# A change to a kernel

A Trainium2 kernel in Tile. Each change is traced through the code before it is run; then its result is given, and at the end why.

## The inputs

From the reference program:

~~~python
D_MODEL = 1024
BATCH = 1
SEQ = 256
DEPTH = 2
N_MIXERS = 2
N_CONV_LAYERS = (DEPTH + 1) // 2
N_ATTN_LAYERS = DEPTH // 2
N_HEADS = 16
HEAD_DIM = D_MODEL // N_HEADS
MOBA_BLOCK = 256
MOBA_TOP_K = 3
Q_CHUNK = 64
CONV_WIDTH = 31
D_FF = 4 * D_MODEL
N_MOD = 6
EPS = 1e-6
kernel_name = "hybrid_conv_moba_adaln_trunk"
_drawn_inputs = setup_inputs
def setup_inputs(seed: int = 0) -> dict:
    key = jax.random.key(seed)
    ks = iter(jax.random.split(key, 32))
    nrm = lambda shape, s: jax.random.normal(next(ks), shape, jnp.float32) * s
    D = D_MODEL
    return {
        "x": nrm((BATCH, SEQ, D), 1.0),
        "c": nrm((BATCH, D), 1.0),
        "ada_w": nrm((DEPTH, D, N_MOD * D), 0.5 * D ** -0.5),
        "ada_b": nrm((DEPTH, N_MOD * D), 0.02),
        "mix_norm_g": 1.0 + nrm((DEPTH, D), 0.1),
        "mlp_norm_g": 1.0 + nrm((DEPTH, D), 0.1),
        "conv_w_in": nrm((N_CONV_LAYERS, D, 2 * D), D ** -0.5),
        "conv_b_in": nrm((N_CONV_LAYERS, 2 * D), 0.02),
        "conv_dw": nrm((N_CONV_LAYERS, CONV_WIDTH, D), CONV_WIDTH ** -0.5),
        "conv_dw_b": nrm((N_CONV_LAYERS, D), 0.02),
        "conv_ln_g": 1.0 + nrm((N_CONV_LAYERS, D), 0.1),
        "conv_ln_b": nrm((N_CONV_LAYERS, D), 0.02),
        "conv_w_out": nrm((N_CONV_LAYERS, D, D), D ** -0.5),
        "conv_b_out": nrm((N_CONV_LAYERS, D), 0.02),
        "attn_w_qkv": nrm((N_ATTN_LAYERS, D, 3 * D), D ** -0.5),
        "attn_q_norm_g": 1.0 + nrm((N_ATTN_LAYERS, HEAD_DIM), 0.1),
        "attn_k_norm_g": 1.0 + nrm((N_ATTN_LAYERS, HEAD_DIM), 0.1),
        "attn_w_o": nrm((N_ATTN_LAYERS, D, D), D ** -0.5),
        "mlp_w1": nrm((DEPTH, D, D_FF), D ** -0.5),
        "mlp_w2": nrm((DEPTH, D_FF, D), D_FF ** -0.5),
    }
def setup_inputs(seed=0):
    import zlib
    import numpy as np
    out = dict(_drawn_inputs(seed))
    spreads = {}
    factors = {'conv_b_in': 8.0,
     'conv_dw_b': 7.632,
     'conv_ln_b': 8.0,
     'conv_b_out': 8.0,
     'attn_q_norm_g': 8.0,
     'attn_k_norm_g': 6.435}
    for name, (base, spread) in spreads.items():
        noise = np.random.default_rng([zlib.crc32(name.encode()), seed]).standard_normal(out[name].shape)
        drawn = base * np.exp(spread * noise) if base else spread * noise
        out[name] = __import__('jax').numpy.asarray(drawn.astype(out[name].dtype))
    for name, factor in factors.items():
        out[name] = (out[name] * factor).astype(out[name].dtype)
    return out
~~~

## The kernel

This version passes the check below. Parts that the changes do not touch are left out, as marked.

~~~python
from contextlib import ExitStack
import concourse.bass as bass
import concourse.tile as tile
from concourse import mybir
from concourse.masks import make_identity
from concourse._compat import with_exitstack
F32 = mybir.dt.float32
F32R = mybir.dt.float32r
I32 = mybir.dt.int32
AF = mybir.ActivationFunctionType
OP = mybir.AluOpType
AX = mybir.AxisListType
P = 128
S = 256
D = 1024
KT = D // P
FF = 4096
H = 16
DH = 64
TAPS = 31
EPS = 1e-6
NE = S + 2
PE_CONV = (2, 3, 4, 5, 6, 7)
DVE_CONV = (0, 1)
@with_exitstack
def trunk(ctx, tc, x, c, ada_w, ada_b, mix_g, mlp_g, w_in, b_in, dw, dw_b, ln_g, ln_b, w_out, b_out,
          w_qkv, qn_g, kn_g, w_o, w1, w2, out):
    nc = tc.nc
    sy, act, dve, pool, pe = nc.sync, nc.scalar, nc.vector, nc.gpsimd, nc.tensor
    ctx.enter_context(tc.manual_schedule(engines={mybir.EngineType.PE}))
    const = ctx.enter_context(tc.tile_pool(name="const", bufs=1))
    wp = ctx.enter_context(tc.tile_pool(name="wp", bufs=3))
    work = ctx.enter_context(tc.tile_pool(name="work", bufs=3))
    small = ctx.enter_context(tc.tile_pool(name="small", bufs=4))
    mmp = ctx.enter_context(tc.tile_pool(name="mmp", bufs=4, space=bass.MemoryType.PSUM))
    axp = ctx.enter_context(tc.tile_pool(name="axp", bufs=3, space=bass.MemoryType.PSUM))
    dram = ctx.enter_context(tc.tile_pool(name="dram", bufs=6, space=bass.MemoryType.DRAM))
    def aux(name):
        return axp.tile([P, 512], F32, name=name, tag="ax")
    def held(name):
        return axp.tile([P, 512], F32, name=name, tag="a1", bufs=1)
    def mm_bank(name):
        return mmp.tile([P, 512], F32, name=name, tag="mm")
# ... lines 44 to 46 left out
    def at(d, f):
        later.append((clock[0] + d, f))
# ... lines 49 to 61 left out
    cp = cctx.enter_context(tc.tile_pool(name="conv", bufs=1))
    sp = cctx.enter_context(tc.tile_pool(name="start", bufs=1))
    kctx = ExitStack()
    kp_ = kctx.enter_context(tc.tile_pool(name="keep", bufs=4))
    ident = const.tile([P, P], F32, name="ident")
    make_identity(nc, ident)
# ... lines 68 to 70 left out
    def stage(name, parts, eng):
        rows = sp.tile([P, P], F32, name=name + "r")
# ... lines 73 to 82 left out
    def stage_t(name, rows):
        n = rows.shape[0]
        ps = aux("vt")
        pe.transpose(ps[:, :n], rows, ident[:n, :n])
        cols[name] = const.tile([P, n], F32, name=name)
        dve.tensor_copy(cols[name], ps[:, :n])
    def V(name, i=0, n=1):
# ... lines 90 to 96 stand in the diff
    dve.memset(warm, 0.0)
    act.activation(warm, warm, AF.Sigmoid)
    rows_b = stage("vb", [("mix", v128(mix_g), 16), ("adab", v128(ada_b), 96)], act)
# ... lines 100 to 111 stand in the diff
    pool.memset(onesD, 1.0 / D)
    hsel = const.tile([P, 32], F32, name="hsel")
    pool.memset(hsel, 0.0)
    for h in range(2):
        pool.memset(hsel[h * DH:(h + 1) * DH, h:h + 1], 1.0 / DH)
    xT = const.tile([P, KT, S], F32, name="xT")
    xh = const.tile([P, KT, NE], F32R, name="xh")
    xl = const.tile([P, KT, NE], F32R, name="xl")
    pool.memset(xh[:, :, S:].bitcast(F32), 0.0)
    pool.memset(xl[:, :, S:].bitcast(F32), 0.0)
    rs_ext = const.tile([P, NE], F32, name="rs_ext")
    pool.memset(rs_ext, 1.0)
    mod = const.tile([P, 2, 6, KT], F32, name="mod")
    gm = const.tile([P, 2, 2, KT], F32, name="gm")
    ones32 = const.tile([P, 32], F32, name="ones32")
# ... lines 127 to 132 stand in the diff
        i = small.tile([P, 16], I32, name="rsq_i", tag="rsq_i")[:, :n]
        dve.tensor_scalar(i, v.bitcast(I32), 1, None, op0=OP.logical_shift_right)
        dve.tensor_scalar(y.bitcast(I32), i, -1.0, float(0x5F3759DF), op0=OP.mult, op1=OP.add)
        for _ in range(3):
            dve.tensor_mul(t, y, y)
            dve.scalar_tensor_tensor(t, t, -0.5, v, op0=OP.mult, op1=OP.mult)
            dve.scalar_tensor_tensor(y, t, 1.5, y, op0=OP.add, op1=OP.mult)
        return y
    def raw():
        return wp.tile([P, 2048], F32, name="raw", bufs=5)
    def load(src):
        r = raw()
        sy.dma_start(r, src)
        return r
    def split(r, pool_kt=3, parts=1):
        wh = wp.tile([P, 2048], F32R, name="wh")
        wl = wp.tile([P, 2048], F32R, name="wl")
        n = 2048 // parts
        for a in range(0, 2048, n):
            act.copy(wh[:, a:a + n], r[:, a:a + n])
            m = a + n - 256 * pool_kt
            dve.tensor_sub(wl[:, a:m], r[:, a:m], wh[:, a:m].bitcast(F32))
            if pool_kt:
                pool.tensor_tensor(wl[:, m:a + n], r[:, m:a + n], wh[:, m:a + n].bitcast(F32), op=OP.subtract)
        return wh, wl
    def kmajor(src):
        return src.rearrange("(k p) n -> p k n", p=P)
    def mm3(ps, wh, wl, ah, al, start, stop, **kw):
        pe.matmul(ps, wh, ah, start=start, stop=False, **kw)
        pe.matmul(ps, wh, al, start=False, stop=False, **kw)
        pe.matmul(ps, wl, ah, start=False, stop=stop, **kw)
        tick()
# ... lines 165 to 175 left out
    def ada_q(l, v, q, r):
        r = r.rearrange("p (k n) -> p k n", k=KT)
        ps = aux("ada")
        for k in range(KT):
            g = k % 4
            pe.matmul(ps[32 * g:32 * g + 32, 0:256], cond[:, k, :], r[:, k, :], start=(k < 4), stop=(k >= 4),
                      tile_position=(0, 32 * g), skip_group_check=True)
        rs = work.tile([P, 256], F32, name="ada_s", bufs=2)
        act.copy(rs, ps[:, :256])
        def fin():
            pc = aux("adac")
# ... lines 187 to 190 left out
    def gemv4(ps, vec32, r, first, last):
        for g in range(4):
            pe.matmul(ps[32 * g:32 * g + 32, 0:256], vec32, r[:, 256 * g:256 * g + 256], start=first, stop=last,
                      tile_position=(0, 32 * g), skip_group_check=True)
    def gemv4_copy(ps):
        rs = work.tile([P, 256], F32, name="ada_s", bufs=2)
        act.copy(rs, ps[:, :256])
        return rs
    def gemv4_cols(rs):
        pc = aux("adac")
        for i in range(2):
            pe.matmul(pc[:, 4 * i:4 * i + 4], rs[:, i * P:(i + 1) * P], sel4, start=True, stop=True)
        return pc[:, :8].rearrange("p (i g) -> p g i", i=2)
    def colsum(vec, put, d=16):
        ps = aux("cs")
        for g in range(4):
            pe.matmul(ps[32 * g:32 * g + 32, 0:256], ones32, vec[:, 256 * g:256 * g + 256], start=True, stop=True,
                      tile_position=(0, 32 * g), skip_group_check=True)
        rs = gemv4_copy(ps)
        at(d, lambda: put(gemv4_cols(rs)))
    ada_ps = {}
    def ada_load(l, v, kp):
        return load(kmajor(ada_w[l, 2 * kp * P:(2 * kp + 2) * P, v * D:(v + 1) * D]))
    def ada_pe(l, v, kp, r, bank=held):
        if kp == 0:
            ada_ps[l, v] = bank("ada")
        for j in range(2):
            gemv4(ada_ps[l, v], cond[:, 2 * kp + j, :], r[:, 1024 * j:1024 * j + 1024],
                  kp == 0 and j == 0, kp == 3 and j == 1)
# ... lines 220 to 226 stand in the diff
        for c0 in (0, 512):
            a = ada_ps[l, v][:, c0:c0 + 512]
            for j in range(2):
                k = 2 * kp + j
                w = r[:, 1024 * j + c0:1024 * j + c0 + 512]
                if k == 0:
                    dve.tensor_scalar(a, w, cond[:, k, 0:1], None, op0=OP.mult)
                else:
                    dve.scalar_tensor_tensor(a, w, cond[:, k, 0:1], a, op0=OP.mult, op1=OP.add)
# ... lines 236 to 264 stand in the diff
        for j in range(4):
            sy.dma_start(Dr[32 * j:32 * j + (8 if j < 3 else 7), :], dw[0, j::4, :])
        dwr = sp.tile([TAPS, len(DVE_CONV), P], F32, name="dwr")
        pool.dma_start(dwr, dw[0].rearrange("t (i p) -> t i p", p=P)[:, :len(DVE_CONV), :])
        return Dr, dwr
    def conv_consts(Dr, dwr):
        T = work.tile([P, D], F32, name="Tq", tag="ada_a", bufs=2)
        dve.transpose(T, Dr)
        dve.tensor_copy(dq.rearrange("p a (g q) -> p (a g) q", g=4), T.rearrange("p (n q) -> p n q", q=32)[:, :, :8])
        ps = aux("dwp")
        for i in DVE_CONV:
            pe.transpose(ps[:, TAPS * i:TAPS * (i + 1)], dwr[:, i, :], ident[:TAPS, :TAPS])
        n = len(DVE_CONV)
        dve.tensor_copy(dwT.rearrange("p a b -> p (a b)"), ps[:, :n * TAPS])
    UT = {}
    def glu(i, psa, psg, ba, bg):
        sg = cp.tile([P, S], F32, name="sg", bufs=3)
        act.activation(sg, psg, AF.Sigmoid, bias=bg)
        UT[i] = cp.tile([P, 288], F32, **({"name": "u", "bufs": 3} if i in PE_CONV else {"name": f"u{i}"}))
# ... lines 284 to 315 stand in the diff
        if t == 0:
            dve.tensor_scalar(v, u[:, 0:S], dwT[:, i, 0:1], V("dw_b", i), op0=OP.mult, op1=OP.add)
        else:
            dve.scalar_tensor_tensor(v, u[:, t:t + S], dwT[:, i, t:t + 1], v, op0=OP.mult, op1=OP.add)
    def load_q(v, q):
        return load(kmajor(ada_w[0, :, v * D + q * 256:v * D + (q + 1) * 256]))
    def load_in(kp, hf):
        r = kp_.tile([P, 2048], F32, name="keep") if hf == 0 else raw()
        for j in range(2):
            sy.dma_start(r[:, 1024 * j:1024 * j + 1024].rearrange("p (a n) -> p a n", a=2),
# ... lines 326 to 337 stand in the diff
    def in_mm(kp, wh, wl, outs):
        ns = (0, 4, 1, 5, 2, 6, 3, 7)
        order = [(n, j) for n in ns for j in range(2)] if kp == 3 else [(n, j) for j in range(2) for n in ns]
        for m, (n, j) in enumerate(order):
            i = 2 * kp + j
            o = 1024 * j + n * P
            mm3(outs[n], wh[:, o:o + P], wl[:, o:o + P], xh[:, i, :S], xl[:, i, :S],
                start=(i == 0 and n % 2 == 0), stop=(i == KT - 1), skip_group_check=True)
            if m % 2 == 1:
                aside(1)
    banks = [mm_bank("ci") for _ in range(4)]
# ... lines 349 to 364 stand in the diff
            fin()
            for i in (2 * q, 2 * q + 1):
                put_h1(i)
        at(3, go)
    shw = cp.tile([P, D], F32, name="shw")
    def shift_h(q):
        fin = ada_q(0, 0, q, rq[0, q])
        def go():
            fin()
            for i in (2 * q, 2 * q + 1):
                put_h2(i)
            for c0 in (0, 512):
                a = shw[:, c0:c0 + 512]
                for j in range(2):
                    k = 2 * q + j
                    w = keep[q][:, 1024 * j + c0:1024 * j + c0 + 512]
                    m = mod[:, 0, 0, k:k + 1]
                    if k == 0:
                        dve.tensor_scalar(a, w, m, None, op0=OP.mult)
                    else:
                        dve.scalar_tensor_tensor(a, w, m, a, op0=OP.mult, op1=OP.add)
        at(3, go)
    lw = None
    for kp in range(4):
        if kp < 3:
# ... lines 390 to 413 stand in the diff
    bias0 = const.tile([P, 2, 4], F32, name="bias0")
    vT, box = {}, {}
    def shares(pc):
        for a in range(2):
            dve.tensor_add(bias0[:, a].rearrange("p (a b) -> p a b", a=2), pc[:, 2 * a:2 * a + 2],
                           V("b_in", 8 * a, 4).rearrange("p (a b) -> p a b", a=2))
        kctx.close()
        vp = box["vp"] = cctx.enter_context(tc.tile_pool(name="convw", bufs=1))
        vt = vp.tile([P, KT, S], F32, name="vT")
        for i in range(KT):
            vT[i] = vt[:, i, :]
        for i in (0, 1, 2, 3):
            glu(i, ev[:, i, :], ev[:, 4 + i, :], bias0[:, 0, i:i + 1], bias0[:, 1, i:i + 1])
# ... lines 427 to 435 stand in the diff
        if kp == 0:
# ... lines 437 to 442 stand in the diff
    r = {}
    for kp in range(4):
        r[2, kp] = ada_load(0, 2, kp)
    wo.append(split(w_out_load(2), 5))
    fin = {}
    def ada0(v, kp):
# ... lines 449 to 523 stand in the diff
        gb = small.tile([P, KT], F32, name="gb")
        dve.tensor_mul(gb, mod[:, 0, 2, :], V("b_out", 0, 8))
        for i in range(KT):
# ... lines 527 to 536 stand in the diff
        else:
            q = work.tile([P, S], F32, name="nsq")
            act.activation(q, xT[:, i, :], AF.Square)
            (pool if i < 6 else dve).tensor_tensor(acc, acc, q, op=OP.add)
        g = gm[:, l, m, i:i + 1]
        act.activation(xh[:, i, :S], xT[:, i, :], AF.Copy, scale=g)
        dve.scalar_tensor_tensor(xl[:, i, :S], xT[:, i, :], g, xh[:, i, :S].bitcast(F32), op0=OP.mult, op1=OP.subtract)
    def norm_shift(l, v):
        sh = mod[:, l, v, :]
        act.copy(xh[:, :, S], sh)
        dve.tensor_sub(xl[:, :, S], sh, xh[:, :, S].bitcast(F32))
    def norm_scale(acc):
        box = []
        def sums():
            ps = aux("nss")
            for t in range(2):
                pe.matmul(ps[:, t:t + 1], acc[:, t * P:(t + 1) * P], onesD, start=True, stop=True)
            v = small.tile([P, 2], F32, name="nv")
            dve.tensor_scalar(v, ps[:, :2], EPS, None, op0=OP.add)
            box.append(rsqrt(v, 2))
        def spread():
            ps = aux("nrs")
            for t in range(2):
                pe.transpose(ps[:, t * P:(t + 1) * P], box[0][:, t:t + 1].to_broadcast([P, P]), ident)
            dve.tensor_copy(rs_ext[:, :S], ps[:, :S])
        at(14, sums)
        at(34, spread)
    def kouter(src, ah, al, gate, l, m, ready=()):
        banks = [mm_bank("ko") for _ in range(4)]
        o8 = [b[:, j * S:(j + 1) * S] for b in banks for j in range(2)]
        for kp in range(4):
            wh, wl = ready[kp] if kp < len(ready) else split(load(kmajor(src[2 * kp * P:(2 * kp + 2) * P, :])))
# ... lines 569 to 571 left out
            for n, j in nj:
                i = 2 * kp + j
                o = 1024 * j + n * P
                mm3(o8[n], wh[:, o:o + P], wl[:, o:o + P], ah[:, i, :], al[:, i, :],
                    start=(i == 0 and n % 2 == 0), stop=(i == KT - 1), skip_group_check=True)
        acc = work.tile([P, S], F32, name="acc", bufs=2)
        norm_shift(l, 3)
        for n in range(KT):
            dve.scalar_tensor_tensor(xT[:, n, :], o8[n], gate[:, n:n + 1], xT[:, n, :], op0=OP.mult, op1=OP.add)
            norm_prep(l, m, n, acc)
        norm_scale(acc)
    kouter(w_out[0], yh, yl, mod[:, 0, 2, :], 0, 1, wo)
    cctx.close()
    def evict(ps, t):
        dve.tensor_mul(t, ps[:, :NE], rs_ext)
# ... lines 587 to 598 stand in the diff
            o = 256 * k
            mm3(p5[:, :NE], wh[:, o:o + P], wl[:, o:o + P], xh[:, k, :], xl[:, k, :], start=(k == 0), stop=(k == KT - 1))
        for f in range(4):
            finish(ps[f], f)
        finish(p5, 4)
        return w5
    def mlp(l, slots):
# ... lines 606 to 608 left out
        with tc.tile_pool(name=f"mlp{l}", bufs=1) as mp:
            sh = mp.tile([P, FF // P, S], F32R, name="sh")
            sl = mp.tile([P, FF // P, S], F32R, name="sl")
            def finish(ps, f):
                t = mp.tile([P, NE], F32, name="tx", bufs=3)
                evict(ps, t)
                s = mp.tile([P, S], F32, name="s2", bufs=4)
                act.activation(s, t[:, :S], AF.Relu, bias=t[:, S:S + 1])
                act.activation(s, s, AF.Square)
                dve.tensor_copy(sh[:, f, :], s)
                dve.tensor_sub(sl[:, f, :], s, sh[:, f, :].bitcast(F32))
            def w1_split(b):
                return split(load(kmajor(w1[l, :, b * 256:(b + 1) * 256])), 5 if l == 0 else 4)
# ... lines 622 to 624 left out
            for b in range(2, FF // 256):
                wh, wl = w1_split(b) if b > 2 else w5
# ... lines 627 to 635 left out
            def put_out(n):
                po = aux("ot")
# ... lines 638 to 645 left out
            for b in range(D // 256):
                ps = [mm_bank("m2") for _ in range(2)]
                for kc in range(4):
                    wh, wl = split(load(kmajor(w2[l, kc * D:(kc + 1) * D, b * 256:(b + 1) * 256])), 5 if l == 0 else 4)
# ... lines 650 to 671 left out
    slots = [[] for _ in range(32)]
    for half, vs in enumerate(seq):
        fs = [lambda l=l, v=v, q=q: ada_dve(l, v, q) for l, v in vs for q in range(4)]
        for n, f in enumerate(fs):
            slots[(1 if half == 0 else 15) + n * 15 // len(fs)].append(f)
    mlp(0, slots)
    with tc.tile_pool(name="attn", bufs=1) as ap:
# ... lines 679 to 682 left out
        for a, w, base in ((0, 128, 0), (128, 256, 128)):
            pool.affine_select(dist[:, a:a + w], dist[:, a:a + w], pattern=[[-1, w]], base=base, channel_multiplier=1,
                               compare_op=OP.is_ge, fill=-1e30)
        slopes = ap.tile([P, H], F32, name="slopes")
        for h in range(H):
            pool.memset(slopes[:, h:h + 1], 2.0 ** (-8.0 * (h + 1) / H))
        oh = ap.tile([P, KT, S], F32R, name="oh")
        ol = ap.tile([P, KT, S], F32R, name="ol")
        qt = (slice(0, 128), slice(128, 384))
# ... lines 692 to 698 stand in the diff
                self.k = [ap.tile([P, S], F32, name="k", bufs=4) for _ in range(2)]
                st = aux("st")
                for z, dst in ((0, self.q), (1, self.k)):
                    for j in range(2):
                        t = tx[z, j]
                        sq = ap.tile([P, S], F32, name="asq", bufs=4)
                        act.activation(sq, t[:, :S], AF.Square, bias=t[:, S:S + 1])
                        g = 2 * z + j
                        pe.matmul(st[32 * g:32 * g + 32, :S], hsel, sq, start=True, stop=True,
                                  tile_position=(0, 32 * g), skip_group_check=True)
                        dve.tensor_scalar(dst[j], t[:, :S], t[:, S:S + 1], None, op0=OP.add)
                self.sr = ap.tile([P, S], F32, name="sr", bufs=2)
                act.copy(self.sr, st[:, :S])
            def norms(self):
                st = aux("stt")
                for tt in range(2):
                    pe.transpose(st[:, tt * P:(tt + 1) * P], self.sr[:, tt * P:(tt + 1) * P], ident)
                vs = small.tile([P, 16], F32, name="vs")
                dve.tensor_scalar(vs.rearrange("p (g t h) -> p t g h", g=4, t=2),
                                  st[:, :S].rearrange("p (t g h) -> p t g h", t=2, g=4)[:, :, :, 0:2], EPS, None,
                                  op0=OP.add)
                self.r = rsqrt(vs, 16)
                self.rb = ap.tile([P, 8, DH], F32, name="rb", bufs=2)
                dve.tensor_copy(self.rb, self.r[:, 8:16, None].to_broadcast([P, 8, DH]))
            def values(self):
# ... lines 724 to 730 left out
                self.vt = ap.tile([P, 4, P], F32, name="vt", bufs=2)
                act.copy(self.vt.rearrange("p a b -> p (a b)"), pvt)
            def keys(self):
# ... lines 734 to 740 left out
            def scores(self, j):
                hd = 4 * self.b + 2 * j
                bias = ap.tile([P, 2, 384], F32, name="bias", bufs=2)
                ss = [aux("ss") for _ in range(2)]
                q, k = self.q[j], self.k[j]
                for tt in range(2):
                    for h in range(2):
                        hs = slice(h * DH, (h + 1) * DH)
                        pe.matmul(ss[h][:, qt[tt]], q[hs, tt * P:(tt + 1) * P], k[hs, 0:(tt + 1) * P],
                                  start=(tt == 0), stop=(tt == 1), skip_group_check=True)
                p = self.p[j] = ap.tile([P, 2, 384], F32, name="p", bufs=2)
                mx = small.tile([P, 4], F32, name="mx")
                sm = small.tile([P, 4], F32, name="sm")
                for h in range(2):
                    pool.tensor_tensor(bias[:, h], dist, slopes[:, hd + h:hd + h + 1].to_broadcast([P, 384]), op=OP.mult)
                    for tt in range(2):
                        o = 4 * j + 2 * tt + h
                        dve.scalar_tensor_tensor(p[:, h, qt[tt]], ss[h][:, qt[tt]], self.r[:, o:o + 1],
                                                 bias[:, h, qt[tt]], op0=OP.mult, op1=OP.add)
                for tt in range(2):
                    dve.tensor_reduce(mx[:, 2 * tt:2 * tt + 2], p[:, :, qt[tt]], axis=AX.X, op=OP.max, negate=True)
                    for h in range(2):
                        o = 2 * tt + h
                        act.activation(p[:, h, qt[tt]], p[:, h, qt[tt]], AF.Exp, bias=mx[:, o:o + 1],
                                       accum_out=sm[:, o:o + 1])
                dve.reciprocal(sm, sm)
                for h in range(2):
                    for tt in range(2):
                        o = 2 * tt + h
                        dve.tensor_scalar(p[:, h, qt[tt]], p[:, h, qt[tt]], sm[:, o:o + 1], None, op0=OP.mult)
            def turn(self, j):
                self.pT[j] = ap.tile([P, 2, 384], F32, name="pT", bufs=2)
                for h in range(2):
                    pt = aux("pt")
                    for n in range(3):
# ... lines 776 to 789 stand in the diff
                dve.tensor_sub(ol[:, i, :], ps, oh[:, i, :].bitcast(F32))
        for b in range(4):
            hb = Heads(b)
            def take(ps, n):
                t = hb.tx[n // 2, n % 2] = ap.tile([P, NE], F32, name="tqkv", bufs=8)
                evict(ps, t)
            def qkv_split(z):
                return split(load(kmajor(w_qkv[0, :, z * D + b * 256:z * D + (b + 1) * 256])), 5)
            if b == 0:
                w5 = four(qkv_split, "qkv", take)
            for z in range(2 if b == 0 else 0, 3):
# ... lines 801 to 814 stand in the diff
                        o = 256 * k + P * j
                        mm3(ps[:, :NE], wh[:, o:o + P], wl[:, o:o + P], xh[:, k, :], xl[:, k, :],
# ... lines 817 to 823 stand in the diff
_OUTS = [((1, 256, 1024), "float32")]
def kernel(**inputs):
    import numpy as np
    import concourse.bacc as bacc
    from concourse.bass_utils import run_bass_kernel_spmd
# ... lines 829 to 834 left out
    for i, (shape, dtype) in enumerate(_OUTS):
# ... lines 836 to 840 left out
~~~

## The check

Each version is built for the chip and then run in the instruction-level simulator with its race detector on. The run must end, and the outputs must be finite and agree with the reference within bounds. A version can fail by a data race, a semaphore race, a deadlock, NaN or inf, wrong values, a read of memory that it has not written, or a refusal by the build. The simulator fills memory that was never written with NaN and refuses most reads of bytes that still belong to an earlier tile. Tile gives a tile its slot at its first write; tiles of one tag take their slots in the order in which the code first writes them, while other ready work may be reordered; a deadlock over slots is found when the kernel is built.

## Change 1, to the kernel above

~~~diff
--- before.py
+++ after.py
@@ -90,7 +90,7 @@
         t, at_ = VEC[name]
         return cols[t][:, at_ + i:at_ + i + n]
     rows_a = stage("va", [("c", v128(c), 8)], sy)
-    xt = sp.tile([P, 2 * 1136], F32, name="xt", tag="xt")[:, :2 * D].rearrange("p (t d) -> p t d", t=2)
+    xt = sp.tile([P, 2 * 1152], F32, name="xt", tag="xt")[:, :2 * D].rearrange("p (t d) -> p t d", t=2)
     for t in range(2):
         sy.dma_start(xt[:, t], x[0, t * P:(t + 1) * P, :])
     warm = small.tile([P, 1], F32, name="warm")
@@ -100,12 +100,12 @@
     cond = const.tile([P, KT, 32], F32, name="cond")
     dve.memset(cond, 0.0)
     stage_t("va", rows_a)
-    stage_t("vb", rows_b)
     csig = small.tile([P, KT], F32, name="csig")
     act.activation(csig, V("c", 0, KT), AF.Sigmoid)
     dve.tensor_mul(cond[:, :, 0], V("c", 0, KT), csig)
-    ones4 = const.tile([P, P], F32, name="ones4")
-    pool.memset(ones4, 1.0 / 512)
+    stage_t("vb", rows_b)
+    ones2 = const.tile([P, P], F32, name="ones2")
+    pool.memset(ones2, 1.0 / S)
     ones1 = const.tile([P, 1], F32, name="ones1")
     pool.memset(ones1, 1.0)
     onesD = const.tile([P, 1], F32, name="onesD")
@@ -127,6 +127,7 @@
     pool.memset(ones32, 1.0)
     sel4 = const.tile([P, 4], F32, name="sel4")
     sel = const.tile([P, 32], F32, name="sel")
+    pool.tensor_copy(sel4, ident[:, 0:P:32])
     def rsqrt(v, n):
         y = small.tile([P, 16], F32, name="rsq_y", tag="rsq_y")[:, :n]
         t = small.tile([P, 16], F32, name="rsq_t", tag="rsq_t")[:, :n]
@@ -220,7 +221,7 @@
         if kp == 3:
             rs = gemv4_copy(ada_ps[l, v])
             return lambda: ada_store(l, v, 0, KT, gemv4_cols(rs))
-    def ada_dve(l, v, kp):
+    def ada_dve(l, v, kp, d=32):
         r = ada_load(l, v, kp)
         if kp == 0:
             ada_ps[l, v] = work.tile([P, D], F32, name="ada_a", bufs=2)
@@ -236,29 +237,34 @@
         def fin():
             colsum(ada_ps[l, v], lambda ps: ada_store(l, v, 0, KT, ps))
         if kp == 3:
-            at(32, fin)
-    xg = cp.tile([P, 2 * 1136], F32, name="xg")
+            at(d, fin)
+    xg = cp.tile([P, 2 * 1152], F32, name="xg")
     xnT = xg[:, :KT * S].rearrange("p (k s) -> p k s", k=KT)
     dq = cp.tile([P, KT, 32], F32, name="dq")
     dwT = cp.tile([P, len(DVE_CONV), TAPS], F32, name="dwT")
     def start_x():
+        for t in range(2):
+            for i in range(0, KT, 4):
+                ps = aux("xtp")
+                for j in range(4):
+                    pe.transpose(ps[:, j * P:(j + 1) * P], xt[:, t, (i + j) * P:(i + j + 1) * P], ident)
+                (act.copy if i else dve.tensor_copy)(xT[:, i:i + 4, t * P:(t + 1) * P],
+                                                     ps.rearrange("p (a b) -> p a b", a=4))
+    def token_factors():
         ssq = small.tile([P, 2], F32, name="ssq0")
-        junk = xg
         for t in range(2):
-            act.activation(junk[:, t * D:(t + 1) * D], xt[:, t], AF.Square, accum_out=ssq[:, t:t + 1])
+            act.activation(xg[:, t * D:(t + 1) * D], xt[:, t], AF.Square, accum_out=ssq[:, t:t + 1])
         v0 = small.tile([P, 2], F32, name="v0")
         dve.tensor_scalar(v0, ssq, 1.0 / D, EPS, op0=OP.mult, op1=OP.add)
         r0 = rsqrt(v0, 2)
-        for i in range(0, KT, 2):
-            ps = aux("xtp")
-            for j in range(2):
-                for t in range(2):
-                    pe.transpose(ps[:, j * S + t * P:j * S + (t + 1) * P], xt[:, t, (i + j) * P:(i + j + 1) * P], ident)
-            act.copy(xT[:, i:i + 2, :].rearrange("p a b -> p (a b)"), ps)
-        ps = held("r0b")
-        for t in range(2):
-            pe.transpose(ps[:, t * P:(t + 1) * P], r0[:, t:t + 1].to_broadcast([P, P]), ident)
-        return ps
+        def spread():
+            ps = aux("r0b")
+            for t in range(2):
+                pe.transpose(ps[:, t * P:(t + 1) * P], r0[:, t:t + 1].to_broadcast([P, P]), ident)
+            dve.tensor_copy(r0x, ps[:, :S])
+            for i in range(KT):
+                pool.tensor_tensor(xnT[:, i, :], xT[:, i, :], r0x, op=OP.mult)
+        at(20, spread)
     def conv_loads():
         Dr = sp.tile([P, D], F32, name="Dr")
         pool.memset(Dr, 0.0)
@@ -284,32 +290,37 @@
         pool.memset(UT[i][:, 0:TAPS - 1], 0.0)
         dve.scalar_tensor_tensor(UT[i][:, TAPS - 1:TAPS - 1 + S], psa, ba, sg, op0=OP.add, op1=OP.mult)
         if i in PE_CONV:
-            du = dram.tile([P, 288], F32, name="du")
-            act.dma_start(du[:, :286], UT[i][:, :286])
+            pool.memset(UT[i][:, TAPS - 1 + S:], 0.0)
+            du = dram.tile([32, 4, 288], F32, name="du")
+            sy.dma_start(du.rearrange("c g x -> g c x"), UT[i])
             UT[i] = du
     GW = {}
     def conv_load(i):
         du = UT[i]
         n = PE_CONV.index(i)
         if n == 2:
-            box["G"] = sp.tile([P, 2 * 1136], F32, name="G2", tag="xt")
-        G = (box["G"] if n in (2, 3) else xg)[:, 1136 * (n % 2):1136 * (n % 2 + 1)].rearrange("p (g x) -> p g x", g=4)
-        pool.memset(G[96:128, :, 283:284], 0.0)
-        for j in range(4):
-            w = 284 if j < 3 else 283
-            sy.dma_start(G[32 * j:32 * j + 32, :, :w], du.rearrange("(g c) x -> c g x", g=4)[:, :, j:j + w])
+            box["G"] = sp.tile([P, 2 * 1152], F32, name="G2", tag="xt")
+        G = (box["G"] if n in (2, 3) else xg)[:, 1152 * (n % 2):1152 * (n % 2 + 1)]
+        flat = du.rearrange("c g x -> c (g x)")
+        src = bass.AP(tensor=flat.tensor, offset=flat.offset, ap=[[1, 4]] + [list(a) for a in flat.ap])
+        sy.dma_start(G[:, :1148], src[:, :, :1148])
+        G = G.rearrange("p (g x) -> p g x", g=4)
         W = work.tile([P, D], F32, name="W", tag="ada_a", bufs=2).rearrange("p (g q m) -> p g q m", g=4, q=8)
         pool.tensor_tensor(W, dq[:, i].rearrange("p (g q) -> p g q", g=4)[:, :, :, None].to_broadcast([P, 4, 8, 32]),
                            sel[:, None, None, :].to_broadcast([P, 4, 8, 32]), op=OP.mult)
         GW[i] = G, W
-    def conv_mm(i, taps):
+    def conv_mm(i, taps, centre=None):
         G, W = GW[i]
         ps = mm_bank("cv")
         for q in range(8):
             for g in range(4):
                 pe.matmul(ps[32 * g:32 * g + 32, :S], W[:, g, q, :], G[:, g, 4 * q:4 * q + S],
                           start=(q == 0), stop=(q == 7), tile_position=(0, 32 * g))
-        act.activation(vT[i], ps[:, :S], AF.Identity, bias=V("dw_b", i))
+        if centre is None:
+            act.activation(vT[i], ps[:, :S], AF.Identity, bias=V("dw_b", i))
+        else:
+            dve.scalar_tensor_tensor(vT[i], ps[:, :S], V("dw_b", i), centre, op0=OP.add, op1=OP.subtract)
+            about(i)
         aside(taps)
     def conv_tap(i, t):
         u, v = UT[i], vT[i]
@@ -326,12 +337,13 @@
                          w_in[0, (2 * kp + j) * P:(2 * kp + j + 1) * P, :].rearrange("p (a n) -> p a n", a=2)
                          [:, :, 512 * hf:512 * hf + 512])
         return r
+    r0x = sp.tile([P, S], F32, name="r0x")
     def put_h1(i):
         g = gm[:, 0, 0, i:i + 1]
-        act.activation(xh[:, i, :S], xnT[:, i, :], AF.Copy, scale=g)
-        dve.scalar_tensor_tensor(xl[:, i, :S], xnT[:, i, :], g, xh[:, i, :S].bitcast(F32), op0=OP.mult, op1=OP.subtract)
+        act.activation(xh[:, i, :S], xT[:, i, :], AF.Copy, scale=g)
+        dve.scalar_tensor_tensor(xl[:, i, :S], xT[:, i, :], g, xh[:, i, :S].bitcast(F32), op0=OP.mult, op1=OP.subtract)
     def put_h2(i):
-        h = sp.tile([P, S], F32, name="h", bufs=3)
+        h = sp.tile([P, S], F32, name="h", bufs=2)
         dve.tensor_scalar(h, xnT[:, i, :], gm[:, 0, 0, i:i + 1], mod[:, 0, 0, i:i + 1], op0=OP.mult, op1=OP.add)
         act.copy(xh[:, i, :S], h)
         dve.tensor_sub(xl[:, i, :S], h, xh[:, i, :S].bitcast(F32))
@@ -349,16 +361,13 @@
     half = [b[:, j * S:(j + 1) * S] for b in banks for j in range(2)]
     rq = {(1, 0): load_q(1, 0)}
     keep = [load_in(0, 0)]
-    r0ps = start_x()
+    start_x()
     ada_q(0, 1, 0, rq[1, 0])()
-    dve.tensor_copy(sel4, ident[:, 0:P:32])
-    dve.tensor_add(sel, ident[:, 0:32], ident[:, 32:64])
-    dve.tensor_add(sel, sel, ident[:, 64:96])
-    dve.tensor_add(sel, sel, ident[:, 96:128])
-    for i in range(KT):
-        dve.tensor_mul(xnT[:, i, :], xT[:, i, :], r0ps[:, :S])
-        if i < 2:
-            put_h1(i)
+    for i in range(2):
+        put_h1(i)
+    pool.tensor_tensor(sel, ident[:, 0:32], ident[:, 32:64], op=OP.add)
+    pool.tensor_tensor(sel, sel, ident[:, 64:96], op=OP.add)
+    pool.tensor_tensor(sel, sel, ident[:, 96:128], op=OP.add)
     def scale_h(q):
         fin = ada_q(0, 1, q, rq[1, q])
         def go():
@@ -390,24 +399,28 @@
             rq[1, kp + 1] = load_q(1, kp + 1)
             keep.append(load_in(kp + 1, 0))
         else:
-            for q in range(4):
+            for q in range(3):
                 rq[0, q] = load_q(0, q)
+            r_h1 = load_in(0, 1)
+            rq[0, 3] = load_q(0, 3)
         wh, wl = split(keep[kp], 0 if kp < 2 else 3, 2 if kp < 2 else 1)
         if kp < 3:
             scale_h(kp + 1)
         else:
-            shift_h(0)
-            at(8, lambda: shift_h(1))
+            at(4, lambda: shift_h(0))
+            at(14, lambda: shift_h(1))
         in_mm(kp, wh, wl, half)
         if kp == 0:
+            token_factors()
             rows_c = stage("vc", [("b_in", v128(b_in), 16), ("dw_b", v128(dw_b), 8), ("ln_g", v128(ln_g), 8),
                                   ("ln_b", v128(ln_b), 8), ("b_out", v128(b_out), 8), ("mlp", v128(mlp_g), 16),
                                   ("qn", qn_g, 1), ("kn", kn_g, 1)], pool)
             lw = conv_loads()
-    w_h1 = split(load_in(0, 1), 2, 2)
-    ev = sp.tile([P, 2 * 1136], F32, name="ev", tag="xt")[:, :2 * D].rearrange("p (n s) -> p n s", n=8)
+    w_h1 = split(r_h1, 2, 2)
+    ev = sp.tile([P, 2 * 1152], F32, name="ev", tag="xt")[:, :2 * D].rearrange("p (n s) -> p n s", n=8)
     for b in (0, 2, 1, 3):
-        (act.copy if b % 2 else dve.tensor_copy)(ev[:, 2 * b:2 * b + 2, :].rearrange("p a b -> p (a b)"), banks[b])
+        dve.tensor_tensor(ev[:, 2 * b:2 * b + 2, :], banks[b].rearrange("p (a s) -> p a s", a=2),
+                          r0x[:, None, :].to_broadcast([P, 2, S]), op=OP.mult)
     banks = [mm_bank("ci") for _ in range(4)]
     half2 = [b[:, j * S:(j + 1) * S] for b in banks for j in range(2)]
     stage_t("vc", rows_c)
@@ -427,9 +440,9 @@
         for i in (2, 3):
             conv_load(i)
         behind.extend(lambda i=i, t=t: conv_tap(i, t) for i in DVE_CONV for t in range(TAPS))
-    at(1, lambda: shift_h(2))
-    at(8, lambda: shift_h(3))
-    at(18, lambda: colsum(shw, shares, 5))
+    at(4, lambda: shift_h(2))
+    at(20, lambda: shift_h(3))
+    at(26, lambda: colsum(shw, shares, 5))
     for kp in range(4):
         wh, wl = split(load_in(kp, 1), 5) if kp else w_h1
         in_mm(kp, wh, wl, half2)
@@ -437,6 +450,7 @@
             conv_consts(*lw)
     for i in range(4, 8):
         glu(i, half2[i - 4], half2[i], V("b_in", i), V("b_in", 8 + i))
+    act.activation(warm, warm, AF.Silu)
     def w_out_load(kp):
         return load(kmajor(w_out[0, 2 * kp * P:(2 * kp + 2) * P, :]))
     wo = [split(w_out_load(kp), 5) for kp in range(2)]
@@ -449,75 +463,87 @@
         fin[v] = ada_pe(0, v, kp, r[v, kp])
     vp = box["vp"]
     m0 = vp.tile([P, S], F32, name="m0")
-    accs = vp.tile([P, 2, S], F32, name="accs")
-    order = (2, 3, 4, 5, 0, 1, 6, 7)
+    order = (2, 3, 0, 1, 4, 5, 6, 7)
     lnsq = {}
-    def about(n):
-        i = order[n]
-        dve.tensor_sub(vT[i], vT[i], m0)
-        sq = lnsq[n] = vp.tile([P, S], F32, name="sq", bufs=3)
-        act.activation(sq, vT[i], AF.Square)
-        if 1 <= n < KT - 2:
-            for z, (src, prev) in enumerate(((vT[i], vT[order[0]]), (sq, lnsq[0]))):
-                pool.tensor_tensor(accs[:, z], prev if n == 1 else accs[:, z], src, op=OP.add)
+    def about(i):
+        lnsq[i] = vp.tile([P, S], F32, name="sq", bufs=4)
+        act.activation(lnsq[i], vT[i], AF.Square)
+    def sums(n):
+        for z, i in enumerate(order[n:n + 2]):
+            for g, src in ((2 * z, vT[i]), (2 * z + 1, lnsq[i])):
+                pe.matmul(vps[32 * g:32 * g + 32, :S], ones32, src, start=(n == 0), stop=(n == 6),
+                          tile_position=(0, 32 * g), skip_group_check=True)
     conv_load(4)
     conv_load(5)
+    for kp in range(2):
+        ada0(2, kp)
     conv_mm(2, 4)
     conv_load(6)
     conv_mm(3, 4)
     conv_load(7)
-    for kp in range(4):
-        ada0(2, kp)
+    ada0(2, 2)
+    mps = aux("mean")
+    for n in range(2):
+        pe.matmul(mps[:, :S], ones2, vT[order[n]], start=(n == 0), stop=(n == 1))
+    act.copy(m0, mps[:, :S])
+    ada0(2, 3)
     for kp in range(4):
         r[4, kp] = ada_load(0, 4, kp)
-    conv_mm(4, 6)
+    conv_mm(4, 8, m0)
     fin[2]()
-    conv_mm(5, 8)
-    conv_mm(6, 8)
-    mps = aux("mean")
-    for n in range(4):
-        pe.matmul(mps[:, :S], ones4, vT[order[n]], start=(n == 0), stop=(n == 3))
-    act.copy(m0, mps[:, :S])
+    for i in (2, 3):
+        dve.tensor_sub(vT[i], vT[i], m0)
+        about(i)
+    conv_mm(5, 12, m0)
     aside(100)
-    for n in range(6):
-        about(n)
-    conv_mm(7, 0)
-    for n in (6, 7):
-        about(n)
+    for i in (0, 1):
+        dve.tensor_sub(vT[i], vT[i], m0)
+        about(i)
+    conv_mm(6, 0, m0)
+    vps = mm_bank("var")
+    sums(0)
+    sums(4)
+    conv_mm(7, 0, m0)
+    sums(2)
     ada0(4, 0)
+    sums(6)
+    rs = gemv4_copy(vps)
     ada0(4, 1)
-    vps = mm_bank("var")
-    def stat(srcs, start, stop):
-        for z, src in enumerate(srcs):
-            for t in range(2):
-                pe.matmul(vps[:, 2 * z + t:2 * z + t + 1], src[:, t * P:(t + 1) * P], onesD,
-                          start=start and z == 0 and t == 0, stop=stop, skip_group_check=True)
-    stat((accs[:, 0], accs[:, 1]), True, False)
-    stat((vT[6], lnsq[6]), False, False)
-    stat((vT[7], lnsq[7]), False, True)
-    vv = small.tile([P, 8], F32, name="vv")
-    dve.tensor_copy(vv[:, 0:2], vps[:, 0:2])
-    dve.tensor_scalar(vv[:, 2:4], vps[:, 2:4], EPS, None, op0=OP.add)
-    dve.tensor_mul(vv[:, 4:6], vv[:, 0:2], vv[:, 0:2])
-    dve.tensor_sub(vv[:, 6:8], vv[:, 2:4], vv[:, 4:6])
-    rl = rsqrt(vv[:, 6:8], 2)
+    pc = aux("lnc")
+    for t in range(2):
+        pe.matmul(pc[:, 4 * t:4 * t + 4], rs[:, t * P:(t + 1) * P], sel4, start=True, stop=True)
     ada0(4, 2)
     ada0(4, 3)
+    pc = pc[:, :8].rearrange("p (t z m) -> p t z m", t=2, z=2)
+    vv = small.tile([P, 2, 2], F32, name="vv")
+    dve.tensor_copy(vv, pc[:, :, 0, :])
+    dve.tensor_add(vv, vv, pc[:, :, 1, :])
+    mean, var = small.tile([P, 2], F32, name="mean"), small.tile([P, 2], F32, name="lnv")
+    dve.tensor_scalar(mean, vv[:, :, 0], 1.0 / D, None, op0=OP.mult)
+    dve.tensor_scalar(var, vv[:, :, 1], 1.0 / D, EPS, op0=OP.mult, op1=OP.add)
+    m2 = small.tile([P, 2], F32, name="m2")
+    dve.tensor_mul(m2, mean, mean)
+    dve.tensor_sub(var, var, m2)
+    rl = rsqrt(var, 2)
+    mps = aux("mps")
+    for t in range(2):
+        pe.transpose(mps[:, t * P:(t + 1) * P], mean[:, t:t + 1].to_broadcast([P, P]), ident)
+    mb = vp.tile([P, S], F32, name="mb")
+    act.copy(mb, mps[:, :S])
     rps = aux("rps")
     for t in range(2):
-        pe.transpose(rps[:, t * P:(t + 1) * P], vv[:, t:t + 1].to_broadcast([P, P]), ident)
-    for t in range(2):
-        pe.transpose(rps[:, S + t * P:S + (t + 1) * P], rl[:, t:t + 1].to_broadcast([P, P]), ident)
+        pe.transpose(rps[:, t * P:(t + 1) * P], rl[:, t:t + 1].to_broadcast([P, P]), ident)
     fin[4]()
     lp = cctx.enter_context(tc.tile_pool(name="lnout", bufs=1))
     yh = lp.tile([P, KT, S], F32R, name="yh")
     yl = lp.tile([P, KT, S], F32R, name="yl")
     for i in range(KT):
-        dve.tensor_sub(vT[i], vT[i], rps[:, :S])
-        dve.tensor_mul(vT[i], vT[i], rps[:, S:])
+        pool.tensor_tensor(vT[i], vT[i], mb, op=OP.subtract)
+        dve.tensor_mul(vT[i], vT[i], rps[:, :S])
         act.activation(vT[i], vT[i], AF.Silu, bias=V("ln_b", i), scale=V("ln_g", i))
         dve.tensor_copy(yh[:, i, :], vT[i])
         dve.tensor_sub(yl[:, i, :], vT[i], yh[:, i, :].bitcast(F32))
+    act.activation(warm, warm, AF.Exp)
     gqk = const.tile([P, 1], F32, name="gqk")
     dve.scalar_tensor_tensor(gqk, V("qn"), DH ** -0.5, V("kn"), op0=OP.mult, op1=OP.mult)
     def residual_bias():
@@ -527,10 +553,7 @@
             dve.tensor_scalar(xT[:, i, :], xT[:, i, :], gb[:, i:i + 1], None, op0=OP.add)
     at(16, residual_bias)
     for kp in range(4):
-        r[3, kp] = ada_load(0, 3, kp)
-    for kp in range(4):
-        at(4 + 8 * kp, lambda kp=kp: ada0(3, kp))
-    at(32, lambda: fin[3]())
+        at(2 + 6 * kp, lambda kp=kp: ada_dve(0, 3, kp, 8))
     def norm_prep(l, m, i, acc):
         if i == 0:
             act.activation(acc, xT[:, i, :], AF.Square)
@@ -587,12 +610,13 @@
     def four(splits, name, finish):
         w = [splits(b) for b in range(2)]
         ps = [mm_bank(name) for _ in range(4)]
-        for k in range(KT):
-            for f in range(4):
-                o = 256 * k + P * (f % 2)
-                wh, wl = w[f // 2]
-                mm3(ps[f][:, :NE], wh[:, o:o + P], wl[:, o:o + P], xh[:, k, :], xl[:, k, :],
-                    start=(k == 0), stop=(k == KT - 1))
+        kf = [(k, f) for k in range(4) for f in range(3)] + [(k, 3) for k in range(4)]
+        kf += [(k, f) for k in range(4, KT) for f in range(4)]
+        for k, f in kf:
+            o = 256 * k + P * (f % 2)
+            wh, wl = w[f // 2]
+            mm3(ps[f][:, :NE], wh[:, o:o + P], wl[:, o:o + P], xh[:, k, :], xl[:, k, :],
+                start=(k == 0), stop=(k == KT - 1))
         wh, wl = w5 = splits(2)
         p5 = held(name)
         for k in range(KT):
@@ -692,7 +716,6 @@
         class Heads:
             def __init__(self, b):
                 self.b, self.tx, self.p, self.pT = b, {}, {}, {}
-                self.po = None
             def stats(self):
                 tx = self.tx
                 self.q = [ap.tile([P, S], F32, name="q", bufs=4) for _ in range(2)]
@@ -776,14 +799,12 @@
                         pe.transpose(pt[:, n * P:(n + 1) * P], self.p[j][:, h, n * P:(n + 1) * P], ident)
                     act.copy(self.pT[j][:, h], pt[:, :384])
             def product(self, j):
-                if j == 0:
-                    self.po = held("po")
-                ps = self.po[:, j * S:(j + 1) * S]
+                ps = aux("po")[:, :S]
                 for n in range(2):
                     for h in range(2):
                         hs = slice(h * DH, (h + 1) * DH)
                         pT = self.pT[j][:, h, 0:256] if n == 0 else self.pT[j][:, h, 256:384]
-                        pe.matmul(ps[hs, n * P:], self.vt[:, 2 * j + n, hs], pT, start=(j == 0 and n == 0),
+                        pe.matmul(ps[hs, n * P:], self.vt[:, 2 * j + n, hs], pT, start=(n == 0),
                                   stop=(n == 1), skip_group_check=True)
                 i = 2 * self.b + j
                 act.copy(oh[:, i, :], ps)
@@ -801,14 +822,14 @@
                 wh, wl = qkv_split(z) if b else w5
                 if z == 2:
                     e = 1.25 if b == 3 else 1
-                    at(6, hb.stats)
-                    at(12 * e, hb.norms)
-                    at(23 * e, hb.keys)
-                    at(24 * e, hb.values)
+                    at(9, hb.stats)
+                    at(15, hb.norms)
+                    at(15 + 13 * e, hb.keys)
+                    at(15 + 14 * e, hb.values)
                     for j in range(2):
-                        at((28 + 10 * j) * e, lambda hb=hb, j=j: hb.scores(j))
-                        at((49 + 18 * j) * e, lambda hb=hb, j=j: hb.turn(j))
-                        at((55 + 18 * j) * e, lambda hb=hb, j=j: hb.product(j))
+                        at(15 + (18 + 10 * j) * e, lambda hb=hb, j=j: hb.scores(j))
+                        at(15 + (39 + 18 * j) * e, lambda hb=hb, j=j: hb.turn(j))
+                        at(15 + (45 + 18 * j) * e, lambda hb=hb, j=j: hb.product(j))
                 for j in range(0 if b else 1, 2):
                     ps = mm_bank("qkv")
                     for k in range(KT):
@@ -817,7 +838,7 @@
                             start=(k == 0), stop=(k == KT - 1))
                     take(ps, 2 * z + j)
         kouter(w_o[0], oh, ol, mod[:, 1, 2, :], 1, 1)
-    mlp(1, [[lambda q=q: ada_dve(1, 5, q)] for q in range(4)])
+    mlp(1, [[]] * 6 + [[lambda q=q: ada_dve(1, 5, q)] for q in range(4)])
 _INS = ["x", "c", "ada_w", "ada_b", "mix_norm_g", "mlp_norm_g", "conv_w_in", "conv_b_in", "conv_dw", "conv_dw_b",
         "conv_ln_g", "conv_ln_b", "conv_w_out", "conv_b_out", "attn_w_qkv", "attn_q_norm_g", "attn_k_norm_g",
         "attn_w_o", "mlp_w1", "mlp_w2"]
~~~

### Trace

1. Hunks in order.
- `xt`/`xg`/`ev`/`G2` widen from 2*1136 to 2*1152. `stage_t("vb")` moves down. `ones4` becomes `ones2` (1/256). `sel4` moves up, and `sel4` and `sel` go to Pool.
- `ada_dve` gains `d`. `start_x` splits into transposes and `token_factors`; bank `a1` is no longer used there. `r0x` is new.
- `du` becomes [32,4,288], `G` is loaded through a hand-built AP, and two pad columns of `UT` are zeroed.
- `conv_mm` gains `centre`. `put_h1` reads `xT`; `h` has 2 bufs; `ev` is scaled by `r0x`. `r_h1` is loaded earlier and several `at` delays change.
- Layer-norm sums go into bank `var` by quadrant; `sq` has 4 bufs; `mb`, `mean`, `lnv`, `m2` are new; `accs` goes.
- `ada_dve(0,3)` replaces `ada0(3)`. `four` is reordered. `po` moves to `ax`. Head delays and the `mlp(1)` slots shift.

2. Early constants. `csig` needs only `V("c")`, from `stage_t("va")`, which stays above it. `sel4` copies `ident[:, 0:P:32]`, a [128,4] SBUF read, after `make_identity`. `sel` is written on Pool before the first `conv_load`. Pool touches no PSUM here. `warm` is memset, so its Silu and Exp stay finite.

3. Does `start_x` fill `xT`? For t=0, i=0 one `ax` bank takes four transposes at columns 0, 128, 256, 384 and is copied to `xT[:, 0:4, 0:128]`. The last trip, t=1 and i=4, writes `xT[:, 4:8, 128:256]`. Four trips cover all of it before `put_h1(0)`.

4. Is the token factor lost from half 1? `put_h1` now yields g·x without r0. The sums are linear, so scaling column s by r0[s] at eviction restores it: `ev[...] = banks[b] * r0x`, with one PSUM input and one SBUF input. The shift share still arrives through `bias0`. Shape is [P,2,256] on all three operands.

Is `r0x` written first? `token_factors` runs after `in_mm(0)`, at clock 16 counting one tick per `mm3`; `at(20, spread)` fires near 36, inside kp=2. `ev` follows clock 64. `xnT` is written in `spread` too, and its first reader is `shift_h(0)` at 52, with `go` at 55. The Square into `xg` precedes `xnT` in the same tile.

5. Shift timing. `shift_h(1)` is due at 62, its `go` at 65, writing `xh` slabs 2 and 3; the second half reads them from 80. `shift_h(2)` at 68 writes slabs 4, 5 near 71, read from 96. `shift_h(3)` at 84 has `go` at 87; slabs 6, 7 are read from 112. `colsum(shw)` at 90 comes after the last `shw` update, and `shares` at 95 closes the keep pool after its last reader at 87.

6. Raw slots, 5 of them. The sequence is rq10, rq11, rq12, rq13, rq00, rq01, rq02, r_h1, rq03, then `load_in(1,1)`. That tenth tile takes rq00's slot, read at 52; it is requested at 80. The eleventh has a slot by rq01's last read (62), the twelfth by rq02's (68). Later, r40 takes r20's slot, and all `ada0(2, …)` calls precede those loads. No cycle.

7. `du` layout. Row p = 32g+c goes to `du[c, g, :]`; 4·32·288 equals 128·288. All 288 columns of `u` exist: 0..29 memset, 30..285 from the GLU, 286..287 from the new memset.

The gather has ap [[1,4],[1152,32],[1,1148]]. Partition 32j+c gets `flat[c, j:j+1148]`, so G[32j+c, g, x] = u[32g+c, x+j]. The largest read of a matmul is q=7: x up to 283, and for g=3 that is element 864+283 = 1147, the last one written. With j=3, x+j reaches 286, a zero pad whose tap 31 has zero weight. The last source element is 31·1152+3+1147 = 36862, below 36864.

Before slicing, the AP's nominal end is 36866, but only the sliced form reaches the DMA. Whether the builder checks at construction is not printed.

8. Is the DMA legal? The SBUF side stays [128, 1148] with partitions in dim 0; only the DRAM side has split dims, so the Trainium skill's DMA warning about later dims stepping partitions does not apply. `load` already pairs [128,2048] with a [128,8,256] view, so unequal ranks are accepted. The AP carries `flat.tensor`, the tile's own handle, by which Tile can order it after the write.

9. Centring. `m0` averages slabs 2 and 3 with 1/256, over 256 channels. `conv_mm(4..7, m0)` computes (ps + dw_b) − m0. Slabs 2, 3, 0, 1 are subtracted separately, 0 and 1 after `aside(100)`. Every slab is centred exactly once.

10. `sq` slots. Creation order is 4, 2, 3, 5, 0, 1, 6, 7 with 4 bufs. Tile 0 waits for a release by `sums(0)` or `sums(4)`. PE order is conv 6, sums(0), sums(4), conv 7, sums(2), sums(6). `sums(0)` needs 2, 3; `sums(4)` needs 4, 5; all four are in the first set. Those release all four slots for 0, 1, 6, 7. No PE instruction ahead of the releases needs a later `sq`. Bank `cv` 7 reuses that of `cv` 4, freed by a DVE read needing only `m0`.

11. Bank `var`. Four quadrants each get start on `sums(0)` only and stop on `sums(6)`, issued last. The Trainium skill's PSUM page gives a zero region as bank × quadrants written, so the four groups do not clear each other. `sel4` picks rows 0, 32, 64, 96: columns v, sq, v, sq. The view "(t z m)" matches 4t+2z+m. The adds give Σv and Σv², then mean, variance + EPS − mean². `mb` is in SBUF for Pool; `rps` in PSUM is read by DVE only. `ax` holds pc, mps, rps: three, and `fin[4]` takes pc's after `vv`.

12. `ada_dve(0,3)`: trips at 2, 8, 14, 20; `fin` at 28, store at 44; `norm_shift` reads after 64 ticks. Ordered.

13. `four`: 12+4+16 = 32 pairs, each bank sees k ascending 0..7. `product`: start per h at n=0 covers quadrants 0–1, then 2–3; n=1 adds on columns 128..255. Correct per bank.

14. Head delays keep their order: stats 9, norms 15, keys 28, values 29, scores 33/43, turn 54/72, product 60/78. For b=3 the last product is due at 93.75, past the i=7 reads by this count; the old 91.25 was past too, so the unseen lines around 569 must decide that; it cannot be closed here. `mlp(1)` has ten slots; their use is left out.

15. Space: +128 B for each widened tile, +1024 for `r0x`, −1024 for `h`, `accs` −2048 against `mb` and `sq` +2048. Growth is small.

16. No fault was followed to a failure. The riskiest new access is the overlapping read of `du`; `src[:, :, :1148]` closes its bounds, and the pad memset its bytes. Residual risks are a builder check on the AP and the unseen flush before the last head's reads. The forecast is a pass.

Verdict before the run: it passes the check (chance of passing: 77 in 100).

### Result

The version passed the check.

## Why change 1 passed

A near version deadlocked:

~~~text
DeadlockException: Deadlock detected!
Tile ada_1378 (needed by I-1379, InstMatmult from kernel.py::194) is waiting for a slot of tag 'a1' of pool 'axp' (bufs=1); all of that tag's slots are held by var_1032.
Tile raw_1814 (needed by I-1815, InstDMACopy from kernel.py::146) is waiting for a slot of tag 'raw' (without tag= or offset=, a tile's tag is its name) of pool 'wp' (bufs=5); all of that tag's slots are held by raw_1161, raw_1163, raw_1165, raw_1167, raw_1701.
[cut]
~~~

From that version to this one:

~~~diff
--- before.py
+++ after.py
@@ -466,5 +466,4 @@
     order = (2, 3, 0, 1, 4, 5, 6, 7)
     lnsq = {}
-    vps = held("var")
     def about(i):
         lnsq[i] = vp.tile([P, S], F32, name="sq", bufs=4)
@@ -502,4 +501,5 @@
         about(i)
     conv_mm(6, 0, m0)
+    vps = mm_bank("var")
     sums(0)
     sums(4)
~~~

The easiest place to break is the variance bank. Its group stays open from `sums(0)` to `sums(6)`, and `ada0(4, 0)` stands between `sums(2)` and `sums(6)`. That call opens `ada` through `bank=held`, tag `a1`, `bufs=1`. `manual_schedule` names PE, so PE order is the order of the code.

`vps = mm_bank("var")` keeps this right: `var` and `ada` then use different tags. In tag `mm` (four slots) the first writes run conv 2, 3, 4, 5, 6, `var`, conv 7. `var` therefore takes conv 3's bank, already read by its Identity activation, and conv 7 takes conv 4's.

The near version had `vps = held("var")`. Its message says ada_1378, needed by the matmul I-1379, waits for `a1`, held by var_1032. That `ada` is likely `ada0(4, 0)`. `var` is released only after `gemv4_copy(vps)`, which needs `sums(6)`, queued on PE behind that matmul. The raw_1814 wait follows: raw_1161 to raw_1167 are likely the `r[4, kp]` tiles, which the blocked calls would free.

The deciding rule comes from the code and the message: a tag's only slot cannot be held across another first write of that tag which PE must run earlier. Since a slot is given at first write, the tag matters here and not the moved line.

On a chip. No chip run of this version is shown, and a pass in the simulator leaves that open.

The trace in hindsight. The forecast was right, but no step tested the slot that the near version lost. Step 10 lists "PE order is conv 6, sums(0), sums(4), conv 7, sums(2), sums(6)"; the code has `ada0(4, 0)` between the last two. Step 11 checks `var`'s quadrants, not its tag.

Recounted and holding: 36862 against 36864 in step 7, clocks 36, 55, 87 and 95 in steps 4 and 5, the `sq` order, 32 pairs in step 13, and 93.75 against 91.25 in step 14.

Step 14's last product rested on left-out lines, and steps 7 and 8 on unprinted builder behaviour for the hand-built AP. The pass settles both for the check only.

To carry over. When a PSUM accumulator's group is interleaved with other work on an engine in manual order, list every first write of its tag between the accumulator's first write and its last read. With `bufs=1`, one such write from that engine ahead of the closing matmul deadlocks the build.
